# A change to a kernel

A Trainium2 kernel in raw Bass. Each change is traced through the code before it is run; then its result is given, and at the end why.

## The inputs

From the reference program:

~~~python
D_MODEL = 1024
BATCH = 1
SEQ = 256
DEPTH = 2
SB_HEAD_DIM = 64
SB_HEADS = D_MODEL // 128
SB_WIDTH = SB_HEADS * SB_HEAD_DIM
SB_BLOCK = 128
SSM_GROUP = 16
SSM_WIDTH = D_MODEL // 4
SSM_GROUPS = SSM_WIDTH // SSM_GROUP
SSM_STATE = 64
SSM_DT_MIN = 1e-3
SSM_DT_MAX = 1e-1
SSM_MAX_RE = -1e-4
CONV_WIDTH = D_MODEL // 4
CONV_K = 3
N_BRANCH = 3
IN_SIZES = (SB_WIDTH, SB_WIDTH, SB_WIDTH, SSM_WIDTH, CONV_WIDTH, CONV_WIDTH, CONV_WIDTH, N_BRANCH * D_MODEL)
IN_COLS = sum(IN_SIZES)
IN_SPLITS = [sum(IN_SIZES[:i + 1]) for i in range(len(IN_SIZES) - 1)]
FF_DIM = 7 * D_MODEL // 2
N_EXPERTS = 8
TOP_K = 2
N_DENSE = (DEPTH + 1) // 2
N_MOE = DEPTH // 2
EPS = 1e-6
kernel_name = 'hybrid_sb_s5_shortconv_moe_trunk'
~~~

The reference program's inputs, by name, type and shape:

~~~text
x: float32 [1, 256, 1024]
norm_mix: float32 [2, 1024]
w_in: float32 [2, 1024, 5632]
ssm_lambda_re: float32 [2, 16, 64]
ssm_lambda_im: float32 [2, 16, 64]
ssm_log_dt: float32 [2, 16]
ssm_b_re: float32 [2, 16, 64, 16]
ssm_b_im: float32 [2, 16, 64, 16]
ssm_c_re: float32 [2, 16, 16, 64]
ssm_c_im: float32 [2, 16, 16, 64]
ssm_d: float32 [2, 256]
ssm_w_glu: float32 [2, 256, 256]
conv_w: float32 [2, 3, 256]
w_br_a: float32 [2, 512, 1024]
w_br_b: float32 [2, 256, 1024]
w_br_c: float32 [2, 256, 1024]
w_out: float32 [2, 1024, 1024]
norm_ffn: float32 [2, 1024]
dense_w_gate: float32 [1, 1024, 3584]
dense_w_up: float32 [1, 1024, 3584]
dense_w_down: float32 [1, 3584, 1024]
moe_w_router: float32 [1, 1024, 8]
moe_w_gate: float32 [1, 8, 1024, 3584]
moe_w_up: float32 [1, 8, 1024, 3584]
moe_w_down: float32 [1, 8, 3584, 1024]
final_norm: float32 [1024]
~~~

## The kernel

This version passes the check below. Parts that the changes do not touch are left out, as marked.

~~~python
import math
import concourse.bass as bass
from concourse import mybir
from contextlib import ExitStack
def trunk_kernel(nc, x, gain_mix, w_in, lam_re, lam_im, log_dt, b_re, b_im, c_re, c_im, ssm_d, w_glu,
                 conv_w, w_br_a, w_br_b, w_br_c, w_out, gain_ffn, dense_gate, dense_up, dense_down,
                 w_router, moe_gate, moe_up, moe_down, gain_final, out):
    F32 = mybir.dt.float32
    F32R = mybir.dt.float32r
    I32 = mybir.dt.int32
    BF16 = mybir.dt.bfloat16
    ALU = mybir.AluOpType
    ACT = mybir.ActivationFunctionType
    AX = mybir.AxisListType
    P = 128
    L = x.shape[0]
    D = x.shape[1]
    DEPTH = w_in.shape[0]
    KT = D // P
# ... lines 20 to 29 left out
    GH = b_re.shape[3]
    SJ = b_re.shape[1] * b_re.shape[2] // P
    FF = dense_gate.shape[2]
    NHC = FF // UC
    FT = UC // P
    NE = w_router.shape[2]
    SLOTS = 96
    ROUNDS = -(-L // SLOTS)
    CAND = ROUNDS * NE
# ... lines 39 to 96 left out
        kind = BLOCKS[n - 2][0]
# ... lines 98 to 103 left out
    RING = 7
    PARTS = 3
    STREAM = [(0, n) for n in MIXER + DENSE] + [(1, n) for n in MIXER]
# ... lines 107 to 110 left out
    GATE_OF = {"A": 0, "B": 1, "C": 2}
    def mixer_source(l, name):
# ... lines 113 to 119 left out
        if name[:2] == "br":
            w = {"A": w_br_a, "B": w_br_b, "C": w_br_c}[name[2]]
            return rows(w[l, UC * n:UC * n + UC, :])
        return cols(w_out[l], UC * n)
    def unit_of(kind, t):
        if kind in ("q", "k", "v", "u", "h", "b", "c"):
            return f"{kind}{t}"
        if kind in ("gA", "gB", "gC", "wo") and t % 2 == 0:
            return f"{kind}{t // 2}"
        return None
    STEPS = [("q", 0), ("q", 1), ("k", 0), ("k", 1), ("v", 0), ("v", 1), ("z", 0), ("bbT", 0),
             ("u", 0), ("softplus", 0), ("h", 0), ("b", 0), ("c", 0), ("tail", 0)]
    BU_AFTER = [0, 1, 3, 4, 6, 7, 9, 10]
    YS_AFTER = [3, 4, 6, 7, 9, 10, 12, 13]
    for t in range(2 * KT):
        STEPS.append(("gC", t) if t < KT else ("gA", t - KT))
# ... lines 136 to 144 stand in the diff
            STEPS.append(("attend", 1))
        if t in YS_AFTER:
            STEPS.append(("ys", YS_AFTER.index(t)))
        if t in BU_AFTER:
            STEPS.append(("bu", BU_AFTER.index(t)))
        if t == 14:
            STEPS.append(("gelu", 0))
    STEPS.append(("glu", 0))
    STEPS += [("gB", t) for t in range(KT)]
    STEPS += [("wo", t) for t in range(KT)]
    GROUPS = [("in", t) for t in range(KT * TT // 4)]
    NOT_WORK = ("z", "softplus", "tail", "attend", "ys", "gelu")
    for l in range(DEPTH):
        GROUPS.append(("rms", l, 0))
        GROUPS += [(l, *s) for s in STEPS if s[0] not in NOT_WORK]
        GROUPS.append(("rms", l, 1))
# ... lines 161 to 164 left out
    WB = 3
    assert NE % 2 == 0
    INDEX = {g: n for n, g in enumerate(GROUPS)}
    class Group:
        def __init__(self, key):
            self.n = INDEX[key]
            self.bank = self.n % WB
            self.done = self.n + 1
    routed = nc.dram_tensor("routed", [CAND * SLOTS, D], F32).ap()
    ctx = ExitStack()
    with ctx:
        def sb(name, shape, dt=F32):
            return ctx.enter_context(nc.sbuf_tensor(name, shape, dt))
        def sem(name):
            return ctx.enter_context(nc.semaphore(name))
# ... lines 180 to 204 left out
        power = sb("power", [P, 5, SJ])
# ... lines 206 to 209 left out
        sig = sb("sig", [P, 2, L])
# ... lines 211 to 226 left out
        cosT = carve(SJ * L).rearrange("p (j n) -> p j n", n=L)
        sinT = carve(SJ * L).rearrange("p (j n) -> p j n", n=L)
        vtmp = carve(2 * L).rearrange("p (t n) -> p t n", n=L)
        rtmp = carve(4 * L).rearrange("p (t n) -> p t n", n=L)
# ... lines 231 to 235 left out
        merged = carve(KT * L).rearrange("p (t n) -> p t n", n=L)
# ... lines 237 to 240 left out
        x_parts = [xs[:, q * KT * L:(q + 1) * KT * L].rearrange("p (k n) -> p k n", n=L) for q in range(2)]
# ... lines 242 to 289 left out
        acc = ctx.enter_context(nc.psum_tensor("acc", [P, 4, 512], F32))
        ssm_y = ctx.enter_context(nc.psum_tensor("ssm_y", [P, CT, L], F32))
        work = ctx.enter_context(nc.psum_tensor("work", [P, WB, 512], F32))
# ... lines 293 to 297 left out
        work_done = sem("work_done")
# ... lines 299 to 327 left out
        angle_ready = sem("angle_ready")
        sincos_ready = sem("sincos_ready")
        f_ready = sem("f_ready")
# ... lines 331 to 336 stand in the diff
        states_used = sem("states_used")
        gelu_in = sem("gelu_in")
        gelu_out = sem("gelu_out")
        glu_ready = sem("glu_ready")
        yb_ready = sem("yb_ready")
        sig_ready = sem("sig_ready")
# ... lines 343 to 348 left out
        br_full = sem("br_full")
# ... lines 350 to 385 left out
        gate_used = sem("gate_used")
# ... lines 387 to 433 left out
        def moe_view(n, u):
            kind = BLOCKS[n][0]
            lo, hi = span_of(kind, u)
            flat = halves[n % 2][:, lo:hi]
# ... lines 438 to 461 left out
        def _(sp):
# ... lines 463 to 466 left out
            for n, (l, name) in enumerate(STREAM):
                if n == 1:
                    sp.wait_ge(params_loaded, 16 * PARAMS)
                if name in ("gC0", "gB0"):
                    if name == "gB0":
                        sp.wait_ge(work_done, Group((l, "gC", KT - 1)).done)
                    elif l:
                        sp.wait_ge(work_done, Group((l - 1, "gB", KT - 1)).done)
                    w = w_br_c[l] if name == "gC0" else w_br_b[l]
                    sp.dma_start(unit_view(br_slot[:, :], "br"), rows(w)).then_inc(br_full, 16)
                if n >= RING:
                    old_l, old = STREAM[n - RING]
                    if old[:2] == "br":
                        sp.wait_ge(work_done, Group((old_l, "g" + old[2], KT - 1)).done)
                    else:
                        sp.wait_ge(lo_ready, SPLIT.index((old_l, old)) + 1)
# ... lines 483 to 536 left out
            sp.wait_ge(work_done, Group((DEPTH - 1, "gB", KT - 1)).done)
            sp.wait_ge(work_done, Group((DEPTH - 1, "wo", KT - 1)).done)
# ... lines 539 to 551 left out
            new = sp.value_load(items[0:1, NE:NE + 1], min_val=0, max_val=CAND - 1)
# ... lines 553 to 558 left out
            with sp.If(n_items > NE):
                with sp.Fori(NE, n_items) as i:
                    old = sp.value_load(items[0:1, bass.ds(i - 1, 1)], min_val=0, max_val=CAND - 1)
                    c = sp.value_load(items[0:1, bass.ds(i, 1)], min_val=0, max_val=CAND - 1)
                    new = sp.value_load(items[0:1, bass.ds(i + 1, 1)], min_val=0, max_val=CAND - 1)
# ... lines 564 to 576 left out
        def _(pe):
            def begin(g):
                if g.n >= WB:
                    pe.wait_ge(*reader(GROUPS[g.n - WB]))
                return work[:, g.bank, :]
            def weights(l, name):
                s = SPLIT.index((l, name))
                pe.wait_ge(lo_ready, s + 1)
                return [unit_view(parts[:, s % PARTS, q, :], name) for q in range(2)]
# ... lines 586 to 589 left out
            def three(a, b, ia, ib):
                return [(a[x][ia], b[y][ib]) for x, y in ((0, 0), (0, 1), (1, 0))]
            def x_tile(k, tokens=slice(0, L)):
                return (slice(0, P), k, tokens)
            def await_x(event, k):
                pe.wait_ge(xs_ready, event * KT + k + 1)
            def accumulate(out_ap, pairs, start=True, stop=True, shared=False):
                for n, (a, b) in enumerate(pairs):
                    last = nc.tensor.matmul(out_ap, a, b, start=start and n == 0,
                                            stop=stop and n == len(pairs) - 1, skip_group_check=shared)
                return last
            def sum_squares(l, part):
                g = Group(("rms", l, part))
                bank = begin(g)
                if (l, part) == (DEPTH - 1, 1):
# ... lines 605 to 608 left out
                    last.then_inc(work_done, 1)
                    return
                if part == 1:
                    pe.wait_ge(sum_ready, (l + 1) * (KT - 1))
                    nc.tensor.matmul(bank[:, 0:L], neg_ones[:, :], rstd[:, :], start=True, stop=True)\
                        .then_inc(work_done, 1)
# ... lines 615 to 619 left out
                last.then_inc(work_done, 1)
            pe.wait_ge(consts_made, 4)
            for t in range(KT * TT // 4):
# ... lines 623 to 625 left out
                bank = begin(g)
# ... lines 627 to 630 left out
                last.then_inc(work_done, 1)
            for l in range(DEPTH):
                sum_squares(l, 0)
                for kind, t in STEPS:
# ... lines 635 to 641 stand in the diff
                            if kind == "q" and t == 0:
                                await_x(3 * l, k)
                            for q in range(2):
                                pairs = three(w, x_parts, x_tile(k, slice(q * P, q * P + P)), x_tile(k))
                                last = accumulate(bank[:, q * L:q * L + L], pairs, start=k == 0 and q == 0,
                                                  stop=k == KT - 1, shared=True)
                        last.then_inc(work_done, 1)
                    elif kind == "v":
                        w = weights(l, f"v{t}")
                        for tt in range(TT):
                            pairs = []
                            for k in range(KT):
                                pairs += three(x_parts, w, x_tile(k, slice(tt * P, tt * P + P)), x_tile(k))
                            last = accumulate(bank[:, tt * UC:tt * UC + UC], pairs)
                        last.then_inc(work_done, 1)
                    elif kind == "z":
# ... lines 658 to 661 left out
                        for n in range(HB):
                            h = t * HB + n
                            r = slice(DH * (h % 2), DH * (h % 2) + DH)
                            nc.tensor.matmul(acc[:, n, 0:L], kT[r, h // 2, 0:P], qT[r, h // 2, :],
                                             start=True, stop=True, skip_group_check=True)
                            last = nc.tensor.matmul(acc[:, n, L:AW], kT[r, h // 2, P:L], qT[r, h // 2, P:L],
# ... lines 668 to 690 left out
                    elif kind == "bbT":
                        pe.wait_ge(bbp_ready, l + 1)
# ... lines 693 to 695 left out
                        last.then_inc(work_done, 1)
                    elif kind == "bu":
# ... lines 698 to 704 left out
                        last.then_inc(work_done, 1)
                    elif kind == "ys":
                        pe.wait_ge(states_ready, l * SJ + t + 1)
# ... lines 708 to 712 left out
                    elif kind == "glu":
                        pe.wait_ge(glu_loaded, 16 * (l + 1))
                        pe.wait_ge(gelu_out, CT * (l + 1))
                        for q in range(CT):
                            last = accumulate(bank[:, q * L:q * L + L],
                                              [(wglu[:, k, q * P:q * P + P], uT[:, k, :]) for k in range(CT)])
# ... lines 719 to 730 stand in the diff
                            if br == "A":
                                pe.wait_ge(attn_read, 2 * l + 2)
                            if br == "B":
                                pe.wait_ge(yb_ready, l + 1)
                        act_in = {"A": qT, "B": uT, "C": hconv}[br]
                        pairs = []
                        for n in range((QW if br == "A" else CW) // UC):
                            if br == "A":
                                w = raw_weights(l, f"brA{n}")
                            else:
                                pe.wait_ge(br_full, 16 * (2 * l + "CB".index(br) + 1))
                                w = unit_view(br_slot[:, :], "br")
# ... lines 743 to 753 stand in the diff
                        last.then_inc(work_done, 1)
                if l == 1:
                    continue
                sum_squares(l, 1)
                def dense_down_product(c):
                    w = weights(0, f"D{c}")
                    pe.wait_ge(hid_split, (c + 1) * FT)
                    for f in range(FT):
                        for n in range(KT):
                            pairs = three(w, [h_parts[:, c % 2, q, f, :] for q in range(2)],
                                          (slice(0, P), f, slice(n * P, n * P + P)), slice(0, P))
                            last = accumulate(acc[:, n // 2, (n % 2) * L:(n % 2) * L + L], pairs,
# ... lines 766 to 768 left out
                for c in range(NHC):
                    for q, name in enumerate((f"G{c}", f"U{c}")):
                        w = weights(0, name)
                        if q == 0:
                            banks = [begin(Group(("dense", c * FT + f))) for f in range(FT)]
# ... lines 774 to 776 left out
                        for k, f in order_kf:
                            if c == 0 and q == 0 and f == 0:
                                await_x(2, k)
                            last = accumulate(banks[f][:, q * L:q * L + L],
                                              three(w, x_parts, x_tile(k, slice(f * P, f * P + P)), x_tile(k)),
                                              start=k == 0, stop=k == KT - 1)
                            if q == 1 and k == KT - 1:
                                last.then_inc(work_done, 1)
# ... lines 785 to 795 left out
            def turn_tokens(t):
# ... lines 797 to 800 left out
                last.then_inc(work_done, 1)
# ... lines 802 to 811 left out
            last.then_inc(work_done, 1)
# ... lines 813 to 818 left out
            last.then_inc(work_done, 1)
# ... lines 820 to 823 left out
            for t in range(TT):
                pairs = [(ones_b[:, :], chosen[:, s, :]) for s in range(t)]
                accumulate(bank[:, t * NE:t * NE + NE], pairs + [(before_me[:, :], chosen[:, t, :])])
            accumulate(bank[:, TT * NE:TT * NE + NE], [(ones_b[:, :], chosen[:, t, :]) for t in range(TT)])\
                .then_inc(work_done, 1)
            for t in (2, 3):
                turn_residual(t)
            def gather_half(half):
# ... lines 832 to 836 left out
                last.then_inc(work_done, 1)
# ... lines 838 to 912 left out
        def _(act):
            chain = [0]
            def link(ins):
                chain[0] += 1
                ins.then_inc(act_chain, 1)
                act.wait_ge(act_chain, chain[0])
            def arrived(g):
                act.wait_ge(work_done, g.done)
                return work[:, g.bank, :]
# ... lines 922 to 940 left out
            def x_high(src, source, value):
                for k in range(KT):
                    act.wait_ge(source, value(k))
                    nc.scalar.activation(x_parts[0][:, k, :], src[:, k, :], ACT.Copy).then_inc(xs_hi_ready, 1)
# ... lines 945 to 951 left out
            def root_mean_square(l, part):
                bank = arrived(Group(("rms", l, part)))
                by_token = (l, part) == (DEPTH - 1, 1)
                dst, n = (token_rstd, TT) if by_token else (rstd[:, :], L)
                nc.scalar.activation(dst, bank[:, 0:n], ACT.Ln, bias=bias[:, 0:1], scale=-1.0 / D)\
                    .then_inc(rms_read, 1)
                act.wait_ge(rms_read, 2 * l + part + 1)
                nc.scalar.activation(dst, dst, ACT.Exp, scale=-0.5).then_inc(rstd_ready, 1)
# ... lines 960 to 974 left out
            for l in range(DEPTH):
                if l:
                    for k in range(KT):
                        square(l, 0, k)
                    root_mean_square(l, 0)
# ... lines 980 to 986 stand in the diff
                    if kind == "q":
                        bank = arrived(Group((l, kind, t)))
                        nc.scalar.activation(qT[:, 2 * t:2 * t + 2, :].rearrange("p t n -> p (t n)"), bank[:, :],
                                             ACT.Copy, scale=SCALE).then_inc(q_ready, 1)
                    elif kind in ("h", "b"):
                        bank = arrived(Group((l, kind, t)))
                        dst = hconv if kind == "h" else bconv
                        nc.scalar.activation(dst[:, :, :].rearrange("p t n -> p (t n)"), bank[:, :], ACT.Copy)\
                            .then_inc(h_conv_ready if kind == "h" else b_conv_ready, 1)
                    elif kind == "bbT":
                        bank = arrived(Group((l, kind, t)))
                        nc.scalar.activation(bbT[:, :, :].rearrange("p t n -> p (t n)"), bank[:, :], ACT.Copy)\
                            .then_inc(bbT_ready, 1)
                    elif kind == "z":
# ... lines 1001 to 1006 left out
                    elif kind == "tail":
                        act.wait_ge(tail_done, 2 * l + t + 1)
                        nc.scalar.activation(attn[:, :, :], attn_z, ACT.Exp).then_inc(w_ready, 1)
                    elif kind == "gelu":
# ... lines 1011 to 1014 left out
                    elif kind == "glu":
                        bank = arrived(Group((l, kind, t)))
                        nc.scalar.activation(bconv[:, :, :].rearrange("p t n -> p (t n)"), bank[:, :],
# ... lines 1018 to 1024 stand in the diff
                    elif kind == "wo":
                        if t == 0:
                            act.preload_act_table_set("natural_log_exp_and_others")
# ... lines 1028 to 1031 left out
                if l == 0:
                    x_high(xnT, xn_ready, lambda k: KT + k + 1)
                    act.wait_ge(zeros_ready, 1)
                    act.dma_start(routed.rearrange("(n p) d -> p n d", p=P),
                                  zeros.unsqueeze(1).to_broadcast([P, CAND * SLOTS // P, D]))\
# ... lines 1037 to 1044 left out
                    for c in range(NHC):
# ... lines 1046 to 1049 left out
                        for n in range(c * FT, c * FT + FT):
# ... lines 1051 to 1055 left out
                            nc.scalar.activation(sig[:, n % 2, :], bank[:, 0:L], ACT.Silu).then_inc(silu_ready, 1)
# ... lines 1057 to 1060 left out
            act.dma_start(g_row, gain_final[0:1, :].to_broadcast([P, D])).then_inc(row_loaded, 16)
# ... lines 1062 to 1082 left out
            def silu_gates(which, i):
                n = BLOCK_AT["gu", which, i if isinstance(i, int) else UNROLLED, 1]
                done = USED_AT[n] + uses_in("gu")
                if isinstance(i, int):
                    act.wait_ge(unit_used, done)
                else:
                    act.wait_ge(unit_used, i * USED + (done - UNROLLED * USED))
# ... lines 1090 to 1093 left out
            def rows_high(i):
                n = BLOCK_AT["d", 1, i if isinstance(i, int) else UNROLLED]
                done = USED_AT[n] + uses_in("d")
                if isinstance(i, int):
                    act.wait_ge(unit_used, done)
                else:
                    act.wait_ge(unit_used, i * USED + (done - UNROLLED * USED))
# ... lines 1101 to 1103 left out
                nc.scalar.activation(y_odd[0:2 * GRP, :], acc[2 * GRP:P, 1, :], ACT.Copy).then_inc(y_moved, 1)
                nc.scalar.activation(y_out[2 * GRP:SLOTS, OUT_COLS:D], acc[SLOTS:P, 0, :], ACT.Copy)
                nc.scalar.activation(y_out[0:SLOTS, 0:OUT_COLS], acc[0:SLOTS, 0, :], ACT.Copy).then_inc(y_high, 1)
# ... lines 1107 to 1131 left out
        def _(dve):
            chain = [0]
            def link(ins):
                chain[0] += 1
                ins.then_inc(dve_chain, 1)
                dve.wait_ge(dve_chain, chain[0])
            def arrived(g):
                dve.wait_ge(work_done, g.done)
                return work[:, g.bank, :]
# ... lines 1141 to 1145 left out
            def split(s):
                n = STREAM.index(SPLIT[s])
                dve.wait_ge(hi_ready, s + 1)
                tt(parts[:, s % PARTS, 1, :], ring[:, n % RING, :], parts[:, s % PARTS, 0, :].bitcast(F32),
                   ALU.subtract).then_inc(lo_ready, 1)
            splits = Splitter(split)
            def x_rest(event, src, k):
                dve.wait_ge(xs_hi_ready, event * KT + k + 1)
                tt(x_parts[1][:, k, :], src[:, k, :], x_parts[0][:, k, :].bitcast(F32), ALU.subtract)\
                    .then_inc(xs_ready, 1)
# ... lines 1156 to 1185 left out
            link(tt(den, lr, lr, ALU.mult))
            link(tt(tmp1, li, li, ALU.mult))
            link(tt(den, den, tmp1, ALU.add))
            link(nc.vector.reciprocal(den, den))
# ... lines 1190 to 1194 left out
            link(tt(tmp1, tmp2, li, ALU.mult))
            link(tt(f_re, f_re, tmp1, ALU.add))
            link(tt(f_re, f_re, den, ALU.mult))
            link(tt(f_im, tmp2, lr, ALU.mult))
            link(tt(tmp1, nr, li, ALU.mult))
            link(tt(f_im, f_im, tmp1, ALU.subtract))
            tt(f_im, f_im, den, ALU.mult).then_inc(f_ready, 1)
# ... lines 1202 to 1205 left out
                squares = late_squares if l == DEPTH - 1 else xnT
                tt(rstd[:, :], squares[:, 0, :] if k == 1 else rstd[:, :], squares[:, k, :], ALU.add)\
                    .then_inc(sum_ready, 1)
# ... lines 1209 to 1225 stand in the diff
                link(last)
                link(tt(p2, pc, pc, ALU.mult))
# ... lines 1228 to 1242 stand in the diff
                    if kind == "k":
                        bank = arrived(Group((l, kind, t)))
                        if l:
# ... lines 1246 to 1248 left out
                    elif kind == "v":
                        bank = arrived(Group((l, kind, t)))
                        nc.vector.tensor_copy(v[:, :, t * UC:t * UC + UC],
                                              bank[:, :].rearrange("p (t n) -> p t n", n=UC)).then_inc(v_ready, 1)
                    elif kind == "u":
                        bank = arrived(Group((l, kind, t)))
                        nc.vector.tensor_copy(uT[:, :, :].rearrange("p t n -> p (t n)"), bank[:, :])\
                            .then_inc(u_ready, 1)
                    elif kind == "softplus":
                        dve.wait_ge(log_ready, 2 * l + t + 1)
                        stt(attn[:, :, :], attn_z, 0.0, attn[:, :, :], ALU.max, ALU.add).then_inc(stay_ready, 1)
                    elif kind == "attend":
                        dve.wait_ge(attn_done, 2 * l + t + 1)
                        nc.vector.tensor_copy(qT[:, 2 * t:2 * t + 2, :], acc[:, 0:2, 0:L]).then_inc(attn_read, 1)
                    elif kind == "c":
                        bank = arrived(Group((l, kind, t)))
# ... lines 1265 to 1275 left out
                        dve.wait_ge(b_conv_ready, l + 1)
                        tt(hconv[:, :, :], hconv[:, :, :], bconv[:, :, :], ALU.mult).then_inc(conv_ready, 1)
                    elif kind == "bu":
# ... lines 1279 to 1284 stand in the diff
                        s_re, s_im = sring[:, t % 4, 0, :], sring[:, t % 4, 1, :]
                        tt(s_re, re, cosT[:, t, :], ALU.mult)
                        tt(s_im, im, cosT[:, t, :], ALU.mult)
                        tt(vtmp[:, 0, :], im, sinT[:, t, :], ALU.mult)
                        tt(vtmp[:, 1, :], re, sinT[:, t, :], ALU.mult).then_inc(bu_read, 1)
                        dve.wait_ge(bu_read, n + 1)
                        link(tt(s_re, s_re, vtmp[:, 0, :], ALU.add))
                        link(tt(s_im, s_im, vtmp[:, 1, :], ALU.subtract))
                        step = mag[:, n:n + 1].to_broadcast([P, L])
                        for s in (s_re, s_im):
                            nc.vector.tensor_tensor_scan(s, step, s, 0.0, ALU.mult, ALU.add).then_inc(scanned, 1)
                    elif kind == "gelu":
                        dve.wait_ge(states_used, l * SJ + SJ)
# ... lines 1298 to 1300 left out
                    elif kind == "glu":
                        dve.wait_ge(glu_ready, l + 1)
                        tt(uT[:, :, :], uT[:, :, :], bconv[:, :, :], ALU.mult).then_inc(yb_ready, 1)
                    elif kind in ("gA", "gB", "gC"):
                        n = gate_number(l, kind[1], t)
                        bank = arrived(Group((l, kind, t)))
                        dve.wait_ge(sig_ready, n + 1)
                        dst = merged[:, t, :] if kind == "gC" else prod
                        tt(dst, sig[:, n % 2, :], bank[:, L:2 * L], ALU.mult).then_inc(gate_used, 1)
                        if kind != "gC":
                            dve.wait_ge(gate_used, n + 1)
                            last = tt(merged[:, t, :], merged[:, t, :], prod, ALU.add)
                            if kind == "gA":
                                link(last)
                            else:
                                last.then_inc(merged_ready, 1)
                                dve.wait_ge(merged_ready, l * KT + t + 1)
                    elif kind == "wo":
                        bank = arrived(Group((l, kind, t)))
# ... lines 1320 to 1322 left out
                            ts(h_gained[:, t, :], hT[:, t, :], gains[:, 2 * l + 1, t:t + 1], None, ALU.mult)\
                                .then_inc(hg_ready, 1)
                        if t >= 2:
# ... lines 1326 to 1333 stand in the diff
                        c, f = n // FT, n % FT
                        dve.wait_ge(hid_hi_ready, n + 1)
                        tt(h_parts[:, c % 2, 1, f, :], hid[:, n % 2, :], h_parts[:, c % 2, 0, f, :].bitcast(F32),
                           ALU.subtract).then_inc(hid_split, 1)
                    for c in range(NHC):
# ... lines 1339 to 1342 left out
                        for n in range(c * FT, c * FT + FT):
                            if n > c * FT:
                                hidden_rest(n - 1)
                            bank = arrived(Group(("dense", n)))
# ... lines 1347 to 1349 left out
                            tt(hid[:, n % 2, :], sig[:, n % 2, :], bank[:, L:2 * L], ALU.mult)\
# ... lines 1351 to 1356 left out
                    for b in range(4):
                        tt(hT[:, 2 * b:2 * b + 2, :].rearrange("p t n -> p (t n)"),
                           hT[:, 2 * b:2 * b + 2, :].rearrange("p t n -> p (t n)"), acc[:, b, :], ALU.add)\
# ... lines 1360 to 1383 left out
            tt(stat[:, :, 2:3], stat[:, :, 1:2], stat[:, :, 0:1], ALU.subtract).then_inc(diff_ready, 1)
# ... lines 1385 to 1486 left out
        def _(pool):
            chain = [0]
            def link(ins):
                chain[0] += 1
                ins.then_inc(pool_chain, 1)
                pool.wait_ge(pool_chain, chain[0])
# ... lines 1493 to 1520 left out
            def ssm_parameters(l):
                if l:
                    pool.wait_ge(states_used, l * SJ)
                    pool.wait_ge(work_done, Group((l - 1, "glu", 0)).done)
                js = slice(l * SJ, l * SJ + SJ)
# ... lines 1526 to 1535 left out
                pc, ps, p2, p3, p4 = [power[:, q, :] for q in range(5)]
                link(nc.gpsimd.memset(cosT[:, :, 0:1], 1.0))
                link(nc.gpsimd.memset(sinT[:, :, 0:1], 0.0))
                link(nc.gpsimd.tensor_copy(pc, cos1[:, js]))
                link(nc.gpsimd.tensor_copy(ps, sin1[:, js]))
                def turn_table(n):
                    old, new = slice(0, n), slice(n, 2 * n)
                    bc = pc.unsqueeze(2).to_broadcast([P, SJ, n])
                    bs = ps.unsqueeze(2).to_broadcast([P, SJ, n])
                    tmp = rtmp[:, :, :].rearrange("p t n -> p (t n)")[:, 0:SJ * n].rearrange("p (j n) -> p j n", n=n)
                    tt(cosT[:, :, new], cosT[:, :, old], bc, ALU.mult)
                    link(tt(tmp, sinT[:, :, old], bs, ALU.mult))
                    tt(sinT[:, :, new], sinT[:, :, old], bc, ALU.mult)
                    link(tt(cosT[:, :, new], cosT[:, :, new], tmp, ALU.subtract))
                    link(tt(tmp, cosT[:, :, old], bs, ALU.mult))
                    last = tt(sinT[:, :, new], sinT[:, :, new], tmp, ALU.add)
                    if 2 * n == L:
                        last.then_inc(tables_ready, 1)
                        return
                    link(last)
                    link(tt(p2, pc, pc, ALU.mult))
                    link(tt(p3, ps, ps, ALU.mult))
                    link(tt(p4, pc, ps, ALU.mult))
                    link(tt(pc, p2, p3, ALU.subtract))
# ... lines 1560 to 1565 stand in the diff
                fi = f_im[:, js].unsqueeze(2).to_broadcast([P, SJ, GH])
                m = [rtmp[:, q, 0:SJ * GH].rearrange("p (j h) -> p j h", h=GH) for q in range(4)]
                link(tt(m[0], braw[:, 0, :, :], fr, ALU.mult))
                link(tt(m[1], braw[:, 1, :, :], fi, ALU.mult))
                link(tt(m[2], braw[:, 1, :, :], fr, ALU.mult))
                link(tt(m[3], braw[:, 0, :, :], fi, ALU.mult))
                for par in range(2):
                    r = slice(par * P // 2, par * P // 2 + P // 2)
                    hs = slice(par * GH, par * GH + GH)
                    for c, op in ((0, ALU.subtract), (1, ALU.add)):
                        dst = bbp[r, c, :].rearrange("p (j h) -> p j h", h=2 * GH)[:, :, hs]
# ... lines 1577 to 1594 stand in the diff
                        mask(w_ready, 2 * l + t + 1, w_masked)
                        if (l, t) == (0, 1):
                            pool.wait_ge(z_done, 2)
                            nc.gpsimd.memset(zeros[:, :], 0.0).then_inc(zeros_ready, 1)
                    elif kind == "bu":
                        pool.wait_ge(scanned, 2 * (l * SJ + t + 1))
                        s_re, s_im = sring[:, t % 4, 0, :], sring[:, t % 4, 1, :]
                        tt(rtmp[:, 0, :], s_re, cosT[:, t, :], ALU.mult)
                        tt(rtmp[:, 1, :], s_im, sinT[:, t, :], ALU.mult)
                        tt(rtmp[:, 2, :], s_re, sinT[:, t, :], ALU.mult)
                        link(tt(rtmp[:, 3, :], s_im, cosT[:, t, :], ALU.mult))
                        link(tt(s_re, rtmp[:, 0, :], rtmp[:, 1, :], ALU.subtract))
                        tt(s_im, rtmp[:, 2, :], rtmp[:, 3, :], ALU.add).then_inc(states_ready, 1)
                        pool.wait_ge(states_ready, l * SJ + t + 1)
# ... lines 1609 to 1618 left out
            for n, (loaded, dst) in enumerate(((early_loaded, xn_tok), (late_loaded, y_late))):
                pool.wait_ge(y_stored, last_item * 16 + 16 * n)
                link(tt(power[:, 0, :], power[:, 1, :], power[:, 2, :], ALU.add))
# ... lines 1622 to 1646 left out
def kernel(**inputs):
# ... lines 1648 to 1653 left out
    for name, a in _lay_out(inputs).items():
        arrays[f"in_{name}"] = a
        args.append(nc.dram_tensor(f"in_{name}", a.shape, _mybir.dt.from_np(a.dtype), kind="ExternalInput").ap())
# ... lines 1657 to 1661 left out
~~~

## The check

Each version is built for the chip and then run in the instruction-level simulator with its race detector on. The run must end, and the outputs must be finite and agree with the reference within bounds. A version can fail by a data race, a semaphore race, a deadlock, NaN or inf, wrong values, a read of memory that it has not written, or a refusal by the build. The simulator fills memory that was never written with NaN and refuses most reads of bytes that still belong to an earlier tile.

## Change 1, to the kernel above

~~~diff
--- before.py
+++ after.py
@@ -136,9 +136,7 @@
         if t == 1:
             STEPS.append(("attend", 0))
         if t == 2:
-            STEPS.append(("z", 1))
-        if t == 3:
-            STEPS.append(("softplus", 1))
+            STEPS += [("z", 1), ("softplus", 1)]
         if t == 4:
             STEPS.append(("tail", 1))
         if t == KT - 1:
@@ -331,6 +329,9 @@
         bbp_ready = sem("bbp_ready")
         bbT_ready = sem("bbT_ready")
         start_ready = sem("start_ready")
+        half_turned = sem("half_turned")
+        late_tables = sem("late_tables")
+        last_gates = sem("last_gates")
         tables_ready = sem("tables_ready")
         scanned = sem("scanned")
         states_ready = sem("states_ready")
@@ -635,7 +636,12 @@
                     if kind in ("gelu", "softplus"):
                         continue
                     g = None if kind in NOT_WORK else Group((l, kind, t))
-                    bank = None if g is None else begin(g)
+                    if (kind, t) == ("gB", KT - 1):
+                        bank = last_banks[1]
+                    elif (kind, t) == ("wo", 1):
+                        continue
+                    else:
+                        bank = None if g is None else begin(g)
                     if kind in ("q", "k", "u", "h", "b", "c"):
                         w = weights(l, f"{kind}{t}")
                         for k in range(KT):
@@ -719,12 +725,19 @@
                         last.then_inc(work_done, 1)
                     elif kind[0] == "g":
                         br = kind[1]
-                        w = weights(l, f"{kind}{t // 2}")
-                        tile = slice((t % 2) * P, (t % 2) * P + P)
-                        pairs = []
-                        for k in range(KT):
-                            pairs += three(w, x_parts, x_tile(k, tile), x_tile(k))
-                        accumulate(bank[:, 0:L], pairs)
+                        def gate_product(to, t):
+                            w = weights(l, f"{kind}{t // 2}")
+                            tile = slice((t % 2) * P, (t % 2) * P + P)
+                            pairs = []
+                            for k in range(KT):
+                                pairs += three(w, x_parts, x_tile(k, tile), x_tile(k))
+                            return accumulate(to[:, 0:L], pairs)
+                        if (br, t) == ("B", KT - 2):
+                            last_banks = [bank, begin(Group((l, kind, t + 1)))]
+                            for n in range(2):
+                                gate_product(last_banks[n], t + n).then_inc(last_gates, 1)
+                        elif (br, t) != ("B", KT - 1):
+                            gate_product(bank, t)
                         if t == 0:
                             if br == "C":
                                 pe.wait_ge(conv_ready, l + 1)
@@ -743,11 +756,20 @@
                             pairs += [(w[:, k, t * P:t * P + P], act_in[:, n * (UC // P) + k, :])
                                       for k in range(UC // P)]
                         accumulate(bank[:, L:2 * L], pairs).then_inc(work_done, 1)
+                    elif kind == "wo" and t == 0:
+                        w = weights(l, "wo0")
+                        banks = [bank, begin(Group((l, "wo", 1)))]
+                        for k in range(KT):
+                            await_x(3 * l + 1, k)
+                            for n in range(2):
+                                last = accumulate(banks[n][:, 0:L],
+                                                  three(w, x_parts, x_tile(k, slice(n * P, n * P + P)), x_tile(k)),
+                                                  start=k == 0, stop=k == KT - 1)
+                                if k == KT - 1:
+                                    last.then_inc(work_done, 1)
                     elif kind == "wo":
                         w = weights(l, f"wo{t // 2}")
                         for k in range(KT):
-                            if t == 0:
-                                await_x(3 * l + 1, k)
                             last = accumulate(bank[:, 0:L],
                                               three(w, x_parts, x_tile(k, slice((t % 2) * P, (t % 2) * P + P)),
                                                     x_tile(k)), start=k == 0, stop=k == KT - 1)
@@ -980,7 +1002,6 @@
                     x_high(xnT, xn_ready, lambda k: 2 * l * KT + k + 1)
                 for kind, t in STEPS:
                     if (kind, t) == ("wo", 0):
-                        act.wait_ge(work_done, Group((l, "gB", KT - 1)).done)
                         x_high(merged, merged_ready, lambda k: l * KT + k + 1)
                     if unit_of(kind, t) is not None:
                         splits.upto(l, unit_of(kind, t))
@@ -1018,7 +1039,11 @@
                                              ACT.Sigmoid).then_inc(glu_ready, 1)
                     elif kind in ("gA", "gB", "gC"):
                         n = gate_number(l, kind[1], t)
-                        bank = arrived(Group((l, kind, t)))
+                        if kind == "gB" and t >= KT - 2:
+                            act.wait_ge(last_gates, 2 * l + t - (KT - 2) + 1)
+                            bank = work[:, Group((l, kind, t)).bank, :]
+                        else:
+                            bank = arrived(Group((l, kind, t)))
                         if n >= 2:
                             act.wait_ge(gate_used, n - 1)
                         nc.scalar.activation(sig[:, n % 2, :], bank[:, 0:L], ACT.Sigmoid).then_inc(sig_ready, 1)
@@ -1209,17 +1234,20 @@
             def turn_table(n):
                 pc, ps, p2, p3, p4 = [power[:, q, :] for q in range(5)]
                 old, new = slice(0, n), slice(n, 2 * n)
-                bc = pc.unsqueeze(2).to_broadcast([P, SJ, n])
-                bs = ps.unsqueeze(2).to_broadcast([P, SJ, n])
-                tmp = rtmp[:, :, :].rearrange("p t n -> p (t n)")[:, 0:SJ * n].rearrange("p (j n) -> p j n", n=n)
-                if n == 32:
+                js = slice(0, SJ // 2) if 2 * n == L else slice(0, SJ)
+                J = js.stop
+                bc = pc[:, js].unsqueeze(2).to_broadcast([P, J, n])
+                bs = ps[:, js].unsqueeze(2).to_broadcast([P, J, n])
+                flat = (vtmp if n <= 64 else rtmp)[:, :, :].rearrange("p t n -> p (t n)")
+                tmp = flat[:, 0:J * n].rearrange("p (j n) -> p j n", n=n)
+                if n == TABLE_AT[0][1]:
                     dve.wait_ge(start_ready, 1)
-                tt(cosT[:, :, new], cosT[:, :, old], bc, ALU.mult)
-                link(tt(tmp, sinT[:, :, old], bs, ALU.mult))
-                tt(sinT[:, :, new], sinT[:, :, old], bc, ALU.mult)
-                link(tt(cosT[:, :, new], cosT[:, :, new], tmp, ALU.subtract))
-                link(tt(tmp, cosT[:, :, old], bs, ALU.mult))
-                last = tt(sinT[:, :, new], sinT[:, :, new], tmp, ALU.add)
+                tt(cosT[:, js, new], cosT[:, js, old], bc, ALU.mult)
+                link(tt(tmp, sinT[:, js, old], bs, ALU.mult))
+                tt(sinT[:, js, new], sinT[:, js, old], bc, ALU.mult)
+                link(tt(cosT[:, js, new], cosT[:, js, new], tmp, ALU.subtract))
+                link(tt(tmp, cosT[:, js, old], bs, ALU.mult))
+                last = tt(sinT[:, js, new], sinT[:, js, new], tmp, ALU.add)
                 if 2 * n == L:
                     last.then_inc(tables_ready, 1)
                     return
@@ -1228,15 +1256,25 @@
                 link(tt(p3, ps, ps, ALU.mult))
                 link(tt(p4, pc, ps, ALU.mult))
                 link(tt(pc, p2, p3, ALU.subtract))
-                link(tt(ps, p4, p4, ALU.add))
+                last = tt(ps, p4, p4, ALU.add)
+                link(last)
+                if 4 * n == L:
+                    nc.vector.tensor_copy(p2, pc).then_inc(half_turned, 1)
+                    dve.wait_ge(half_turned, 1)
             prod = vtmp[:, 0, :]
-            TABLE_AFTER = {("h", 0): 32, ("b", 0): 64, ("c", 0): 128}
+            TABLE_AT = [(("v", 0), 4), (("v", 1), 8), (("v", 1), 16), (("v", 1), 32), (("h", 0), 64),
+                        (("c", 0), 128)]
             for l in range(DEPTH):
                 if l:
                     normalise(l, 0)
                 for kind, t in STEPS:
+                    if (kind, t) == ("gB", KT - 2):
+                        dve.wait_ge(last_gates, 2 * l + 2)
+                        x_rest(3 * l + 1, merged, 0)
+                    if (kind, t) == ("gB", KT - 1):
+                        x_rest(3 * l + 1, merged, 1)
                     if (kind, t) == ("wo", 0):
-                        for k in range(KT):
+                        for k in range(2, KT):
                             x_rest(3 * l + 1, merged, k)
                     if unit_of(kind, t) is not None:
                         splits.upto(l, unit_of(kind, t))
@@ -1279,6 +1317,8 @@
                         n = l * SJ + t
                         bank = arrived(Group((l, kind, t)))
                         dve.wait_ge(tables_ready, l + 1)
+                        if l == 0 and t == SJ // 2:
+                            dve.wait_ge(late_tables, 1)
                         if t >= 4:
                             dve.wait_ge(states_used, n - 3)
                         re, im = bank[:, 0:L], bank[:, L:2 * L]
@@ -1326,8 +1366,9 @@
                             add_square(l, t - 1)
                         if t == KT - 1:
                             add_square(l, t)
-                    if l == 0 and (kind, t) in TABLE_AFTER:
-                        turn_table(TABLE_AFTER[kind, t])
+                    for step, n in TABLE_AT:
+                        if l == 0 and step == (kind, t):
+                            turn_table(n)
                 if l == 0:
                     normalise(l, 1)
                     def hidden_rest(n):
@@ -1560,6 +1601,9 @@
                     link(tt(ps, p4, p4, ALU.add))
                 for n in (1, 2):
                     turn_table(n)
+                if l == 0:
+                    nc.gpsimd.tensor_copy(p2, pc).then_inc(start_ready, 1)
+                    pool.wait_ge(start_ready, 1)
                 pool.wait_ge(ssm_loaded, 64 * (l + 1))
                 pool.wait_ge(f_ready, 1)
                 fr = f_re[:, js].unsqueeze(2).to_broadcast([P, SJ, GH])
@@ -1577,18 +1621,30 @@
                         link(tt(dst, m[2 * c][r], m[2 * c + 1][r], op))
                     link(ts(cblk[r, 0, :, hs], craw[r, 0, :, :], 1.0, None, ALU.mult))
                     link(ts(cblk[r, 1, :, hs], craw[r, 1, :, :], -1.0, None, ALU.mult))
-                nc.gpsimd.tensor_copy(p2, pc).then_inc(bbp_ready, 1)
+                nc.gpsimd.tensor_copy(den, tmp1).then_inc(bbp_ready, 1)
                 pool.wait_ge(bbp_ready, l + 1)
-                for n in (4, 8, 16):
-                    turn_table(n)
-                if l == 0:
-                    nc.gpsimd.tensor_copy(p2, pc).then_inc(start_ready, 1)
-                else:
-                    for n in (32, 64, 128):
+                if l:
+                    for n in (4, 8, 16, 32, 64, 128):
                         turn_table(n)
+            def turn_late_tables():
+                pool.wait_ge(half_turned, 1)
+                n, js = L // 2, slice(SJ // 2, SJ)
+                old, new = slice(0, n), slice(n, L)
+                bc = power[:, 0, js].unsqueeze(2).to_broadcast([P, SJ // 2, n])
+                bs = power[:, 1, js].unsqueeze(2).to_broadcast([P, SJ // 2, n])
+                tmp = rtmp[:, 2:4, :].rearrange("p t n -> p (t n)").rearrange("p (j n) -> p j n", n=n)
+                tt(cosT[:, js, new], cosT[:, js, old], bc, ALU.mult)
+                link(tt(tmp, sinT[:, js, old], bs, ALU.mult))
+                tt(sinT[:, js, new], sinT[:, js, old], bc, ALU.mult)
+                link(tt(cosT[:, js, new], cosT[:, js, new], tmp, ALU.subtract))
+                link(tt(tmp, cosT[:, js, old], bs, ALU.mult))
+                tt(sinT[:, js, new], sinT[:, js, new], tmp, ALU.add).then_inc(late_tables, 1)
+                pool.wait_ge(late_tables, 1)
             for l in range(DEPTH):
                 ssm_parameters(l)
                 for kind, t in STEPS:
+                    if (l, kind, t) == (0, "tail", 0):
+                        turn_late_tables()
                     if kind == "softplus":
                         mask(stay_ready, 2 * l + t + 1, stay_masked)
                     elif kind == "tail":
~~~

### Trace

1. Hunks in order.
- STEPS: ("softplus",1) moves from after gC3 to right after ("z",1), still at t=2.
- Semaphores: new `half_turned`, `late_tables`, `last_gates`.
- PE dispatch: gB7 takes `last_banks[1]`; ("wo",1) is skipped.
- PE gates: `gate_product`. At gB6 two work banks are filled in columns 0:256, each with a `last_gates` increment.
- PE wo: wo0 and wo1 are interleaved over k in two banks.
- ACT: the wait on gB7's `work_done` before x_high(merged) goes. gB6 and gB7 sigmoids wait on `last_gates`.
- DVE `turn_table`: vtmp as temporary for n<=64, half of the SJ columns at n=128, copy to p2 at n=64.
- DVE: new table schedule; `x_rest` 0 and 1 move before gB6 and gB7; bu 4 of layer 0 waits `late_tables`.
- Pool: `start_ready` moves ahead of the B products; `bbp_ready` rides on a copy den <- tmp1; tables 4..64 of layer 0 go to DVE; `turn_late_tables` before ("tail",0).

2. Sizes. KT=8, L=256, SJ = 16*64/128 = 8, WB=3. vtmp holds 2*256=512 elements; at n=64 the temporary is 8*64=512 and fits. At n=128, J=4 gives 512 elements of rtmp, which is rtmp[:,0:2]. Pool's late temporary is rtmp[:,2:4], also 4*128=512. The two are disjoint. DVE writes cosT and sinT columns 0:4, Pool columns 4:8. No overlap.

3. Can the early `start_ready` let DVE trample Pool's m products in rtmp? DVE turns 4..64 use vtmp only. The n=128 turn follows DVE's ("c",0), whose `bank = arrived(Group((l, kind, t)))` waits on PE's work_done. PE reached c after bbT, where `pe.wait_ge(bbp_ready, l + 1)` stands, and Pool increments that after linked reads of m. Closed.

4. Power. Pool builds pc and ps for n=1,2, links, copies p2 and waits `start_ready`; it then leaves power alone in layer 0, since the bbp copy now names den and tmp1. DVE waits `start_ready` at n=4, the first TABLE_AT entry. The order is 4, 8, 16, 32, 64, 128. At n=64, 4*64=256, so p2 is copied after linked pc and ps and `half_turned` becomes 1. Pool's late turn waits for that, then reads pc, ps and old columns 0:128. All sources exist.

5. `nc.gpsimd.tensor_copy(den, tmp1)`: DVE's last read of den is `tt(f_im, f_im, den, ALU.mult).then_inc(f_ready, 1)`, and Pool waits `f_ready` first. tmp1 was linked before that. The definitions of den and tmp1 are left out, so scope, shape and aliasing cannot be checked. What vtmp may overlay is left out too.

6. `late_tables`: Pool sets it before any bu, and DVE waits at bu 4. Pool's wait for `half_turned` needs DVE past h. DVE gets there through softplus 0, fed by ACT, without Pool's tail. No cycle. In `turn_late_tables` the first product is unlinked, but a linked op follows it before it is reread. On GPSIMD each core serves its own 16 partitions, so these same-partition chains need no data from another core.

7. softplus 1: DVE waits log_ready 2l+2 from ACT's z step, which comes before gC3 on ACT. PE does z1 after gC2 and after DVE's attend 0, both earlier. Pool's relative order is unchanged. No cycle in the printed lines.

8. The last gates on PE. At gB6, `begin` for gB7 waits the reader of gB4, since WB=3. DVE has passed gB4 before its new wait. gate_product(6), +1; gate_product(7), +1; then the branch matmuls of gB6 into `bank[:, L:2 * L]` with work_done +1; then those of gB7. work_done stays in group order.

9. DVE at gB6: `dve.wait_ge(last_gates, 2 * l + 2)` stands before `splits.upto(l, unit_of(kind, t))`, with unit gB3, the unit PE needs for both products. Does that deadlock? It does if upto stops exactly at the named unit. It does not if it runs at least one unit ahead, which PARTS=3 leaves room for. Splitter's body is left out, so this remains open and the verdict does not rest on it.

10. `x_rest(3 * l + 1, merged, 0)` at gB6 waits for ACT's x_high 0, which follows ACT's gB7 sigmoid. That sigmoid needs last_gates 2l+2 and gate_used for gB5, both available. ACT then needs merged_ready for k=0, from gB0. ACT stops at k=6 until DVE's gB6, which needs only the sigmoid already done and PE. No cycle. Overwriting x_parts is safe: ACT and DVE have both seen the second last_gates, after which PE's gB reads only br_slot and uT.

11. wo0 and wo1: `begin` for wo0 waits gB5, for wo1 gB6; wo2 waits gB7. xs_ready rises in order k=0,1 then 2..7, matching await_x. At k=7 wo0 increments first, then wo1. Counts agree.

12. Bank use of the early sigmoid. ACT at gB7 waits `act.wait_ge(last_gates, 2 * l + t - (KT - 2) + 1)`, for l=0 the value 2, then reads `bank[:, 0:L]`. After that same increment PE runs `accumulate(bank[:, L:2 * L], pairs)` for gB6 and then gB7. A work bank is 512 fp32, which is 2 KiB, so both column halves sit in one PSUM bank. Does anything make PE wait for the sigmoid? In the gate path the printed PE waits are attn_read or yb_ready, conv_ready, and br_full; none follows sig_ready. The only reader wait is `begin`, already spent for gB7 back at gB6.

13. Columns differ, so the bytes do not overlap. The Trainium skill's PSUM page, however, says that two engines on the same bank and quadrant at once collide, disjoint columns included, and must be guarded by bank rather than by address. Before the change ACT waited work_done, after both halves; that ordering is gone for these two gates.

14. Timing. For gB6 PE spends 24 matmuls on gate 7 before returning to bank 6, so overlap there is less likely, though unordered. For gB7 PE has two branch matmuls for gB6 (CW=256, two 128-row slices) and then writes bank 7. N=256 warm costs at least about 109 ns each, so that write starts no sooner than roughly 0.2 µs after the increment at full rate. By the ScalarE page, ACT's sigmoid takes about 186 + 0.833*256, near 0.4 µs. The two can meet in bank 7, once per layer. The finding is a bank conflict.

15. Weighing. Table halves, x_parts reuse and counts close. The unordered ACT read against PE writes in the gB6 and gB7 banks rests on printed lines. The possible hang of step 9 depends on an unseen class, and a splitter that runs ahead removes it. Whether the detector judges by bank rather than by byte is the main doubt. The forecast is a PSUM bank conflict at the last gB gates of layer 0.

Verdict before the run: it fails with a data race (chance of passing: 38 in 100).

### Result

The version failed with a data race.

~~~text
PsumBankConflict: PSUM bank conflict (core 0): PE WRITE(work) and the earlier Activation READ(work) both use PSUM bank 7, partitions 0-31, and nothing orders them: the earlier instruction is Activation instruction #96 and engine PE is only synchronized with Activation instructions through #93.
Prior Instruction I-11909 : ACT Activation wait:S[gate_used]>=21 out=[dt.float32@sig_set:[[512, 128], [1, 256]]] in=[dt.float32@work_set+1024:[[1536, 128], [1, 256]], 0, 1, 0] func=ActivationFunctionType.Sigmoid  update:S[sig_ready]++1
Current Instruction I-2713 :  PE Matmult wait:S[br_full]>=32 out=[dt.float32@work_set+1280:[[1536, 128], [1, 256]]] in=[dt.float32@arena_set+4608:[[16392, 128], [1, 256]], dt.float32@br_slot_set+768:[[2048, 128], [1, 128]]] start_tensor_calc=True stop_tensor_calc=False tile_size=(128, 128) tile_position=(0, 0) 
~~~

## Trying a fix

Step 12 found it. The message hits gB6: #96 waits `gate_used` 21, so n=22; PE writes work_set+1280, 256 past ACT's +1024, with `br_slot` offset 768, t=6. PE must wait for `sig_ready` before both branch products; gB7 has the same gap.

~~~diff
--- before.py
+++ after.py
@@ -756,4 +756,6 @@
                             pairs += [(w[:, k, t * P:t * P + P], act_in[:, n * (UC // P) + k, :])
                                       for k in range(UC // P)]
+                        if br == "B" and t >= KT - 2:
+                            pe.wait_ge(sig_ready, (3 * l + 2) * KT + t + 1)
                         accumulate(bank[:, L:2 * L], pairs).then_inc(work_done, 1)
                     elif kind == "wo" and t == 0:
~~~

The counts are 23 and 24 in layer 0 and 47 and 48 in layer 1, so each sigmoid finishes before PE writes its bank again. The sigmoids need only `last_gates` and `gate_used` of gB4 and gB5, so no cycle shows. The unseen splitter could still block ACT if it waits for gB7's `work_done` at gB6. A fault later in layer 0 or in layer 1 may also have been hidden, which keeps some doubt. Chance of passing: 85 in 100.

The patched version passed the check.

The run confirms that these PE waits order both gates' branch products behind their sigmoids and that no second fault shows; the patched version was not run on a chip. The patch cures the fault. It gives up the overlap of each sigmoid with the branch product into its own bank and keeps the early sigmoids. The feared splitter block was a guess at left-out lines and did not occur; the wait for gB7 was not tested alone.

## Why change 1 failed

The rule comes from the Trainium skill's PSUM page: a PE write and an ACT read of one bank and quadrant need an order, even at disjoint columns. In the passing kernel `arrived(Group((l, kind, t)))` held ACT until PE had written both halves.

A chip is exposed: the page gives `PSUM_COLLISION` and mostly wrong data for an overlap. Whether these two meet in time was not run.

The trace in hindsight. The forecast was right, and steps 12 and 13 decided it.

Step 12, "the printed PE waits are attn_read or yb_ready, conv_ready, and br_full": `weights` also waits `lo_ready`; gates 6 and 7 share unit gB3, so the value is reached before the first gate product and the conclusion holds.

Step 14 weighs overlap in time and calls gB6 less likely, though unordered. The message rests on the missing order alone and names gB6.

The patched version passes with the splitter call, the `den` copy and the table turns unchanged, so the doubts of steps 5 and 9 close in the simulator. Steps 5 and 9 rested on left-out lines, steps 8 and 11 on the left-out `reader`. The detector does judge by bank. Step 1, "tables 4..64 of layer 0 go to DVE", is loose: the diff moves 4, 8 and 16, while DVE already turned 32 and 64.

To carry over. When a reader of a PSUM bank is released while another engine still has to access the same bank and quadrant, look for an order between the two, by a direct wait or through another engine. Disjoint columns do not replace it.
